# A change to a kernel

A Trainium2 kernel in Tile. Each change is traced through the code before it is run; then its result is given, and at the end why.

## The inputs

From the reference program:

~~~python
D_MODEL = 1024
BATCH = 1
SEQ = 1024
DEPTH = 2
GRID_W = 64
CTX_LEN = 256
EPS = 1e-6
N_MOD = 6
RET_HEADS = 4
RET_DK = 128
RET_DV = 128
RET_CHUNK = 128
ROPE_BASE = 10000.0
FNET_GROUPS = 4
FNET_CH = 128
DN_HEADS = 4
DN_DK = 128
DN_DV = 128
DN_CHUNK = 64
DN_CONV = 3
SGU_GROUPS = 4
SGU_CH = 128
SGU_CHUNK = 128
MOE_GROUPS = 4
MOE_EXP_PER_GROUP = 8
MOE_EXPERTS = MOE_GROUPS * MOE_EXP_PER_GROUP
MOE_TOP_K = 2
MOE_HIDDEN = 512
MOE_BLOCK = 128
RET_QK = RET_HEADS * RET_DK
RET_V = RET_HEADS * RET_DV
FNET_W = FNET_GROUPS * FNET_CH
E_K = RET_QK
E_V = 2 * RET_QK
E_G = 2 * RET_QK + RET_V
E_F = 2 * RET_QK + 2 * RET_V
EVEN_IN = E_F + FNET_W
EVEN_MIX = RET_V + FNET_W
DN_QK = DN_HEADS * DN_DK
DN_V = DN_HEADS * DN_DV
SGU_W = SGU_GROUPS * SGU_CH
O_K = DN_QK
O_V = 2 * DN_QK
O_Z = 2 * DN_QK + DN_V
O_A = O_Z + DN_V
O_U = O_A + 4 * DN_HEADS
O_S = O_U + SGU_W
ODD_IN = O_S + SGU_W
ODD_MIX = DN_V + SGU_W
kernel_name = 'hybrid_prefix_diffusion_block'
F32 = jnp.float32
~~~

The reference program's inputs, by name, type and shape:

~~~text
x: float32 [1, 1024, 1024]
c: float32 [1, 1024]
ctx: float32 [1, 256, 1024]
c_ctx: float32 [1024]
norm1_w: float32 [2, 1024]
norm2_w: float32 [2, 1024]
ada_w: float32 [2, 1024, 6144]
ada_b: float32 [2, 6144]
even_w_in: float32 [1, 1024, 2560]
ret_decay_logit: float32 [1, 2, 4]
ret_gn_w: float32 [1, 512]
even_w_out: float32 [1, 1024, 1024]
odd_w_in: float32 [1, 1024, 3088]
dn_conv_w: float32 [1, 3, 1536]
dn_a_log: float32 [1, 2, 4]
dn_dt_bias: float32 [1, 2, 4]
dn_norm_w: float32 [1, 128]
sgu_w: float32 [1, 4, 128, 128]
sgu_b: float32 [1, 4, 128]
odd_w_out: float32 [1, 1024, 1024]
router_g_w: float32 [2, 1024, 4]
router_g_b: float32 [2, 4]
router_e_w: float32 [2, 1024, 32]
router_e_b: float32 [2, 32]
moe_w_gate: float32 [2, 32, 1024, 512]
moe_w_up: float32 [2, 32, 1024, 512]
moe_w_down: float32 [2, 32, 512, 1024]
final_norm_w: float32 [1024]
~~~

## The kernel

This version passes the check below. Parts that the changes do not touch are left out, as marked.

~~~python
import math
from contextlib import ExitStack
import numpy as np
import concourse.bass as bass
import concourse.tile as tile
from concourse import mybir
F32 = mybir.dt.float32
F32R = mybir.dt.float32r
BF16 = mybir.dt.bfloat16
F16 = mybir.dt.float16
I32 = mybir.dt.int32
AF = mybir.ActivationFunctionType
OP = mybir.AluOpType
AX = mybir.AxisListType
PSUM = bass.MemoryType.PSUM
DRAM = bass.MemoryType.DRAM
P = 128
D = 1024
KD = D // P
NCTX = 256
NLAT = 1024
NTOK = NCTX + NLAT
# ... lines 23 to 29 stand in the diff
    inv = np.power(np.float32(10000.0), -(np.arange(32, dtype=np.float32)) / np.float32(32)).astype(np.float32)
    row = (t // 64).astype(np.float32)
    col = (t % 64).astype(np.float32)
    ang = np.concatenate([row[:, None] * inv, col[:, None] * inv], -1).astype(np.float32).astype(np.float64)
    cs, sn = np.cos(ang).T.astype(np.float32), np.sin(ang).T.astype(np.float32)
    c["rope_c"] = np.concatenate([cs, cs], 0)
    c["rope_s"] = np.concatenate([sn, -sn], 0)
    k = np.arange(128)
    th = 2 * np.pi * ((k[:, None] * k[None, :]) % 128) / 128
    nrm = 2.0 ** -8.5
    c["ch_cs"] = (np.concatenate([np.cos(th), -np.sin(th)], 1) * nrm).astype(np.float32)
    p = (np.arange(8)[:, None] + 8 * np.arange(128)[None, :])
    th = 2 * np.pi * ((k[:, None, None] * p[None]) % 1024) / 1024
    c["tok_cs"] = np.stack([np.cos(th), np.sin(th)], 2).astype(np.float32).reshape(128, -1)
    p = (np.arange(2)[:, None] + 2 * np.arange(128)[None, :])
    th = 2 * np.pi * ((k[:, None, None] * p[None]) % 256) / 256
    c["tokc_cs"] = (2 * np.stack([np.cos(th), np.sin(th)], 2)).astype(np.float32).reshape(128, -1)
    c["ident"] = np.eye(128, dtype=np.float32)
    i = np.arange(128)
    c["dist"] = np.abs(i[:, None] - i[None, :]).astype(np.float32)
    c["pos"] = np.stack([127.0 - i, i, np.zeros(128), np.zeros(128)], 1).astype(np.float32)
    c["row1"] = np.tile(np.concatenate([i + 1.0, 128.0 - i])[None], (128, 1)).astype(np.float32)
    c["tri_s"] = (i[:, None] < i[None, :]).astype(np.float32)
    c["tri_ui"] = (i[:, None] <= i[None, :]).astype(np.float32)
    c["tri_li"] = (i[:, None] >= i[None, :]).astype(np.float32)
    mk = []
    for l in range(7):
        b = 1 << l
        blk = (i[:, None] // (2 * b)) == (i[None, :] // (2 * b))
        odd = (i // b) % 2 == 1
        low = blk & odd[:, None] & ~odd[None, :]
        if l == 0:
            mk += [(np.eye(128) - low) / 4096, (np.eye(128) - low.T) / 4096]
        else:
            mk += [(np.eye(128) - low)[:, ~odd] / 4096, (np.eye(128) - low.T)[:, odd] / 4096]
    c["lvl"] = np.concatenate(mk, 1).astype(np.float32)
    c["far"] = np.concatenate([np.where(i[:, None] <= i[None, :], 0.0, -1e30), np.where(i[:, None] >= i[None, :], 0.0, -1e30)], 1).astype(np.float32)
    c["desc"] = np.tile((8.0 - np.arange(8))[None], (128, 1)).astype(np.float32)
    c["iota"] = np.tile(np.arange(128)[None], (128, 1)).astype(np.float32)
    tv = [list(range(10)), [n - 2 for n in ORDER1] + [0, 0]]
    c["tokv"] = np.concatenate([2.0 * (np.array(x)[None] * 128 + i[:, None]) + 1 for x in tv], 1).astype(np.float32)
    return c
CONSTS = host_consts()
class InOrder:
    def __init__(self, emit, engine):
        self.emit, self.engine, self.last = emit, engine, None
    def __getattr__(self, name):
        def call(*a, **k):
            r = getattr(self.engine, name)(*a, **k)
            if self.last is not None:
                self.emit.after(r, self.last)
            self.last = r
            return r
        return call
class Ordered:
    def __init__(self, emit, nc):
        self.tensor, self.vector, self.scalar = [InOrder(emit, e) for e in (nc.tensor, nc.vector, nc.scalar)]
        self.gpsimd, self.sync = nc.gpsimd, nc.sync
class Emit:
    def __init__(self, tc, t, out, dbg=None):
        self.tc, self.nc, self.t, self.out = tc, tc.nc, t, out
        self.dbg = dbg or {}
    def copy_act(self, out, in_, scale=1.0):
        self.nc.scalar.activation(out, in_, AF.Copy, scale=scale)
    def rsqrt(self, pool, x, n, name, scale=1.0, eps=EPS):
        v = self.nc.vector
        xe = pool.tile([P, n], F32, name=name + "_x", tag=name + "_x")
        xh = pool.tile([P, n], F32, name=name + "_h", tag=name + "_h")
        y = pool.tile([P, n], F32, name=name + "_y", tag=name + "_y")
        s = pool.tile([P, n], F32, name=name + "_s", tag=name + "_s")
        si = pool.tile([P, n], I32, name=name + "_i", tag=name + "_i")
        v.tensor_scalar(out=xe, in0=x, scalar1=scale, scalar2=eps, op0=OP.mult, op1=OP.add)
        v.tensor_scalar(out=xh, in0=xe, scalar1=-0.5, scalar2=None, op0=OP.mult)
        v.tensor_scalar(out=si, in0=xe.bitcast(I32), scalar1=1, scalar2=None, op0=OP.logical_shift_right)
        v.tensor_scalar(out=y.bitcast(I32), in0=si, scalar1=-1.0, scalar2=float(0x5F3759DF), op0=OP.mult, op1=OP.add)
        for _ in range(3):
            v.tensor_tensor(out=s, in0=y, in1=y, op=OP.mult)
            v.tensor_tensor(out=s, in0=s, in1=xh, op=OP.mult)
            v.scalar_tensor_tensor(out=y, in0=s, scalar=1.5, in1=y, op0=OP.add, op1=OP.mult)
        return y
    def after(self, inst, other):
        self.tc.add_manual_dep(inst.ins, other.ins.name, mybir.DependencyInfo(mybir.DependencyClass.NoSync, mybir.DependencyReason.DATA), reason="order")
    def split(self, pool, raw, shape, name, after=None):
# ... lines 113 to 336 left out
    def inproj0(self, st, hT, W, wsp, sg, ps, bg, pool):
# ... lines 338 to 358 left out
        for u, (s, b) in enumerate(units):
            what, ch = seq[s]
            t0, n = BLKS[b]
            if b == 0:
                if what == "k" and ch == 0:
# ... lines 364 to 367 left out
                if what == "q" and ch == 0:
                    ret = self.ret_begin(ps)
                if ch % 2 == 0:
                    pieces = self.wpiece(wsp, W, cols[what] + ch * P)
                w[s] = next(pieces)
                if what == "f":
# ... lines 374 to 378 left out
            if what == "f":
                nc.scalar.activation(ft[ch][:, t0:t0 + n], acc[:, 0:n], AF.Copy)
            else:
                self.evac0(what, ch, b, t0, n, acc, sg, rope)
# ... lines 383 to 393 left out
    def evac0(self, what, ch, b, t0, n, acc, sg, rope):
        nc = self.nc
        e = sg.tile([P, 512], F32, name="e", tag="e")
        dst = {"q": self.qT_d, "k": self.kT_d, "g": self.gT_d}[what]
        if what in "qk" and b > 0:
# ... lines 399 to 404 left out
        else:
            nc.scalar.activation(e[:, 0:n], acc[:, 0:n], AF.Silu if what == "g" else AF.Copy)
# ... lines 407 to 722 left out
    def route_part(self, ps, a, n, tag):
# ... lines 724 to 789 left out
        Bs = [sm(P) for _ in range(2 if n == 1 else 3)]
# ... lines 791 to 897 left out
    def moe(self, layer, t0, tail=None):
# ... lines 899 to 905 left out
        with ExitStack() as st:
# ... lines 907 to 989 left out
            def first(e):
                ahead(10)
                w = [have.pop(0) for _ in range(6)]
# ... lines 993 to 1004 left out
            for e in range(32):
                nxt = first(e + 1) if e < 31 else None
                if e > 0:
                    next(over, 0)
# ... lines 1009 to 1062 left out
    def layer1(self):
# ... lines 1064 to 1081 left out
        with ExitStack() as s1:
# ... lines 1083 to 1107 left out
            self.wo.update(self.load_wout(None, t["odd_w_out"][0], self.wsc, (3, 2), wo_at))
            mm, hh = self.mm, {}
            for i in range(10):
                if 0 < i < 8:
                    while self.steps < 7 + i // 2:
                        next(self.chain)
                    mm[i] = self.dn_out(self.co, ps, ORDER1[i])
                if 0 < i < 9:
                    hh[i - 1] = self.outproj(1, wk, ps, ORDER1[i - 1], *mm.pop(i - 1), self.wo)
                if i > 1:
                    self.router(1, wk, ps, i - 2, *hh.pop(i - 2))
                    if i - 2 in (2, 5, 7):
                        self.route_part(ps, *{2: (0, 3, "c0"), 5: (3, 3, "c0"), 7: (6, 2, "c1")}[i - 2])
            ckst.close()
    def delta_chain(self, ck, ps):
        S = [ck.tile([P, 4, P], F32, name=f"S{d}", bufs=1) for d in range(2)]
        self.OF = {}
        o0, o1 = list(range(10)), [1, 0] + list(range(9, 1, -1))
        for j in range(10):
            self.steps = j
            gens = [self.dn_chunk(ck, ps, o[j], d, S[d], j) for d, o in enumerate((o0, o1))]
            while gens:
                gens = [g for g in gens if next(g, 0) is None]
                if gens:
                    yield
            self.steps = j + 1
            yield
    def combine(self, wk, i):
        nc = self.nc
        v = nc.vector
        x = wk.tile([P, D], F32, name="x", tag="x", bufs=3)
        y = wk.tile([P, 2, D], F32, name="y2", tag="y2")
        r0 = i * P
        nc.sync.dma_start(y, self.y2_d[2 * r0:2 * r0 + 2 * P, :].rearrange("(p k) d -> p k d", k=2))
        if i in (0, 2):
            self.G2 = self.bcast(wk, self.mod_row(0, 1 if i < 2 else 0, 5), "G2")
        nc.sync.dma_start(x, self.x1_d[r0:r0 + P, :])
        (v if i == 0 else nc.gpsimd).tensor_tensor(out=y[:, 0], in0=y[:, 0], in1=y[:, 1], op=OP.add)
        v.tensor_tensor(out=y[:, 0], in0=y[:, 0], in1=self.G2, op=OP.mult)
        v.tensor_tensor(out=x, in0=x, in1=y[:, 0], op=OP.add)
        if i >= 2:
            nc.gpsimd.dma_start(self.x2_d[r0:r0 + P, :], x)
        ss = wk.tile([P, 1], F32, name="ss", tag="ss")
        xn = wk.tile([P, D], F32, name="xn", tag="xn", bufs=3)
        nc.scalar.activation(xn, x, AF.Square, accum_out=ss)
        r = self.rsqrt(wk, ss, 1, "nr", scale=1.0 / D)
        nc.scalar.activation(xn, x, AF.Copy, scale=r)
        return xn
    def inproj_s(self, sg, ps, i, hT):
        nc = self.nc
        v = nc.vector
        b, o = self.place(i)
        if i == 1:
            acc = ps.tile([P, 512], F32, name="acc", tag="acc", bufs=3)
            w = self.ws[1]
            for k in range(KD):
                self.mm3(acc[0:16, 0:256], w[0][:, k, 248:264], w[1][:, k, 248:264], hT[0][0][:, k, :], hT[0][1][:, k, :], k == 0, k == KD - 1)
            ac = sg.tile([16, 256], F32, name="ac", tag="e")
            nc.scalar.activation(ac, acc[0:16, 0:256], AF.Copy)
            tp = ps.tile([P, 2, 16], F32, name="tp", tag="tp", bufs=2)
            for j in range(2):
                self.nc.tensor.transpose(tp[:, j, :], ac[:, j * P:(j + 1) * P], self.ident[0:16, 0:16])
            v.tensor_copy(self.abt[:, 0:2, :], tp)
        if i < 2:
            return
        s = sg.tile([P, 512], F32, name="s", tag="e")
        for half, w in enumerate(self.ws):
            acc = ps.tile([P, 512], F32, name="acc", tag="acc", bufs=3)
            for k in range(KD):
                self.mm3(acc[:, 0:264], hT[b][0][:, k, o:o + P], hT[b][1][:, k, o:o + P], w[0][:, k, :], w[1][:, k, :], k == 0, k == KD - 1)
            n = 264 if half == 0 else 248
            nc.scalar.activation(s[:, half * 264:half * 264 + n], acc[:, 0:n], AF.Gelu)
            if half:
                v.tensor_copy(self.abt[:, i, :], acc[:, 248:264])
        nc.gpsimd.dma_start(self.s_d[i * P:(i + 1) * P, :], s)
        s6 = sg.tile([P, 4, 6], F32, name="s6", tag="s6")
        for g in range(4):
            v.bn_stats(out=s6[:, g, :], in_=s[:, g * P:(g + 1) * P])
            v.bn_aggr(out=self.smv[:, i - 2, g, :], in_=s6[:, g, :])
    def sgu(self, sg, ps, i, wsT, sb):
# ... lines 1188 to 1194 stand in the diff
        yield
        tp = ps.tile([P, 4, P], F32, name="tp", tag="tp", bufs=2)
        for g in range(4):
# ... lines 1198 to 1205 stand in the diff
        W = t["odd_w_in"][0]
        cw = cp.tile([P, 12, 3], F32, name="cw")
        for j in range(3):
            nc.sync.dma_start(cw[:, :, j], t["dn_conv_w"][0, j:j + 1, :].rearrange("a (b p) -> p (a b)", p=P))
        pst, gst = ExitStack(), ExitStack()
        nw = self.cst.tile([P, 1], F32, name="dnw")
        nc.sync.dma_start(nw, t["dn_norm_w"].rearrange("a p -> p a"))
        self.wo, self.wsc = {}, [nw] * 4 + [None] * 4
        gp = self.sp = pool(gst, name="gp", bufs=1)
        dp = pool(gst, name="dp", bufs=3)
        wsT = cp.tile([P, 4, P], F32, name="wsT")
        sb = cp.tile([P, 4, P], F32, name="sb")
        nc.sync.dma_start(sb, t["sgu_b"].rearrange("a g p -> a (g p)").to_broadcast([P, 512]).rearrange("q (g p) -> q g p", g=4))
        order = (0, 1, 9, 2, 8, 3, 7, 4, 6, 5)
        nc = self.nc = Ordered(self, nc)
        v = nc.vector
        now, live = [0], []
        def start(g, every=1):
            live.append((g, every, now[0]))
# ... lines 1225 to 1231 stand in the diff
            yield from self.dn_gates(gp, ps)
            var = gp.tile([P, 32], F32, name="var")
            v.tensor_copy(var.rearrange("p (i g) -> p i g", g=4), self.smv[:, :, :, 1])
            r = self.rsqrt(gp, var, 32, "sr")
            v.tensor_copy(self.smv[:, :, :, 1], r.rearrange("p (i g) -> p i g", g=4))
            for i in range(0, 10, 3):
                yield from self.dn_decay(dp, order[i:i + 3])
        def preps():
            g = [self.dn_prep(pp, ps, n, 8 if i else 2) for i, n in enumerate(order)]
            k = 0
            while g:
                for x in [x for i, x in enumerate(g[:3]) if k >= 11 * (i + 10 - len(g)) - (6 if i + 10 - len(g) else 0)]:
                    if next(x, 0) == 0:
                        g.remove(x)
# ... lines 1246 to 1252 stand in the diff
            r = raw.tile([P, KD, P], F32, name="raw1", tag="raw1")
            nc.sync.dma_start(r, W[:, c0:c0 + P].rearrange("(k p) c -> p k c", p=P))
            w[s] = self.wring.tile([P, 2112], F32R, name="wr", tag="raw")[:, 0:2048].rearrange("p (s k c) -> p s k c", s=2, k=KD)
            for _ in range(4):
                yield
            nc.scalar.activation(w[s][:, 0], r, AF.Copy)
            yield
            for k in (0, 4):
                v.tensor_tensor(out=w[s][:, 1, k:k + 4], in0=r[:, k:k + 4], in1=w[s][:, 0, k:k + 4].bitcast(F32), op=OP.subtract)
                yield
        w = {}
        names = [(what, ch) for what in "kvqzu" for ch in range(4)]
        units = [(s, b) for s in range(18) for b in range(3) if b or s < 8] + [(s, b) for b in (1, 2) for s in (18, 19)]
        for s in range(2):
            for _ in piece(s):
                pass
        gate = gates()
        start(gate)
        for s, b in units:
            if s + 2 not in w and s + 2 < 20:
                start(piece(s + 2))
            what, ch = names[s]
            conv = {"k": 4, "v": 8, "q": 0}.get(what)
            if (what, ch, b) == ("v", 0, 0):
                for _ in gate:
                    pass
                gst.close()
                pp = self.sp = pool(pst, name="pp1", bufs=1)
# ... lines 1281 to 1287 stand in the diff
                self.chain = self.delta_chain(ck, ps)
            if (what, ch, b) == ("z", CHAIN0, 1):
                for _ in prep:
                    pass
                pst.close()
# ... lines 1293 to 1298 stand in the diff
                self.mm3(acc[:, 0:n], w[s][:, 0, k, :], w[s][:, 1, k, :], hT[b][0][:, k, :], hT[b][1][:, k, :], k == 0, k == KD - 1)
                if k in ((2, 5, 7) if b == 0 else (1, 2, 3, 5, 6, 7)):
                    beat()
            if conv is None:
                e = sg.tile([P, 512], F32, name="e", tag="e")
                nc.scalar.activation(e, acc, AF.Silu if what == "z" else AF.Gelu)
                nc.gpsimd.dma_start((self.zT_d if what == "z" else self.uT_d)[ch * P:(ch + 1) * P, t0:t0 + n], e)
            else:
                start(self.conv1(sg, ps, what, ch, b, n, conv, cw, acc))
            if s == 19:
                self.wo.update(self.load_wout(None, t["odd_w_out"][0], self.wsc, [(1,), (0,)][b - 1], wo_at))
            if s == 18 and b == 2:
                self.mm = {0: self.dn_out(self.co, ps, ORDER1[0])}
        self.nc = tc.nc
    def conv1(self, sg, ps, what, ch, b, n, conv, cw, acc):
        nc = self.nc
        v = nc.vector
        L = NCTX if b == 0 else NLAT
        if b < 2:
            self.xr = sg.tile([P, NLAT + 2], F32, name="xr", tag="xr")
            v.memset(self.xr[:, 0:1], 0.0)
            v.memset(self.xr[:, L + 1:L + 2], 0.0)
        xr = self.xr
        o = 1 + (512 if b == 2 else 0)
        nc.scalar.activation(xr[:, o:o + n], acc[:, 0:n], AF.Copy)
        if b == 1:
            return
        yield
        y = sg.tile([P, NLAT], F32, name="cy", tag="cy")[:, 0:L]
        c = conv + ch
        nc.scalar.activation(y, xr[:, 1:L + 1], AF.Copy, scale=cw[:, c, 1:2])
        yield
        v.scalar_tensor_tensor(out=y, in0=xr[:, 0:L], scalar=cw[:, c, 0:1], in1=y, op0=OP.mult, op1=OP.add)
        yield
# ... lines 1333 to 1339 stand in the diff
            for j in range(0, L // P, 4):
                m = min(4, L // P - j)
                tp = ps.tile([P, 4, P], F32, name="tp", tag="tp", bufs=2)
                for q in range(m):
                    nc.tensor.transpose(tp[:, q, :], yt[:, j + q, :], self.ident)
                nc.scalar.activation(yt[:, j:j + m], tp[:, 0:m], AF.Copy)
                yield
            nc.gpsimd.dma_start(self.v_d[g0:g0 + L, ch * P:(ch + 1) * P].rearrange("(m p) c -> p m c", p=P), yt)
# ... lines 1348 to 1354 stand in the diff
            nc.tensor.matmul(p[:, m:m + 1], lhsT=xr[:, m * P:(m + 1) * P], rhs=self.one, start=True, stop=True)
        s = self.rq if what == "q" else self.rk1
        n0 = 0 if what == "q" else g0 // P
        v.tensor_copy(s[:, n0:n0 + L // P, ch], p[:, 0:L // P])
        if ch == 3:
            yield
            f = s[:, n0:n0 + L // P].rearrange("p m h -> p (m h)")
            v.tensor_copy(f, self.rsqrt(self.sp, f, L // 32, f"qr{b}"))
    def gate_weights(self, sg, ps, wsT):
        nc = self.nc
        wsr = sg.tile([P, 4, P], F32, name="e", tag="e")
        nc.sync.dma_start(wsr, self.t["sgu_w"][0].rearrange("g p q -> p g q"))
        yield
        yield
        yield
        yield
        tp = ps.tile([P, 4, P], F32, name="tp", tag="tp", bufs=2)
        for g in range(4):
            self.nc.tensor.transpose(tp[:, g, :], wsr[:, g, :], self.ident)
        nc.scalar.activation(wsT, tp, AF.Copy)
    def dn_gates(self, gp, ps):
        nc, t = self.nc, self.t
        v = nc.vector
        rt = self.rt
        al = gp.tile([P, 8], F32, name="al")
        dt = gp.tile([P, 8], F32, name="dtb")
        nc.sync.dma_start(al, t["dn_a_log"].rearrange("a d h -> a (d h)").to_broadcast([P, 8]))
        nc.sync.dma_start(dt, t["dn_dt_bias"].rearrange("a d h -> a (d h)").to_broadcast([P, 8]))
        tri = gp.tile([P, 3, P], F32, name="tri3")
        nc.sync.dma_start(tri[:, 0], t["k_tri_ui"])
        nc.sync.dma_start(tri[:, 1], t["k_tri_li"])
        v.memset(tri[:, 2], 1.0)
        self.far = gp.tile([P, 2, P], F32, name="far")
        nc.sync.dma_start(self.far, t["k_far"].rearrange("p (d c) -> p d c", d=2))
        def T(name, pool=gp):
            return pool.tile([P, 10, 8], F32, name=name)
        x, u, gl = T("gx_"), T("gu_"), T("gl_")
        self.beta, self.G, self.eg, self.et, self.el, self.neg = [T(n, rt) for n in ("dbeta", "dG", "deg", "det", "del", "dneg")]
        bc = lambda a: a[:, None, :].to_broadcast([P, 10, 8])
        nc.scalar.activation(al, al, AF.Exp)
        v.tensor_scalar(out=al, in0=al, scalar1=-1.0, scalar2=None, op0=OP.mult)
        v.tensor_tensor(out=x, in0=self.abt[:, :, 0:8], in1=bc(dt), op=OP.add)
        v.scalar_tensor_tensor(out=u, in0=x, scalar=-1.0, in1=x, op0=OP.mult, op1=OP.max)
        nc.scalar.activation(u, u, AF.Exp, scale=-1.0)
        nc.scalar.activation(self.beta, self.abt[:, :, 8:16], AF.Exp, scale=-1.0)
        nc.scalar.activation(u, u, AF.Ln, bias=1.0)
        v.tensor_scalar(out=x, in0=x, scalar1=0.0, scalar2=None, op0=OP.max)
        v.tensor_tensor(out=x, in0=x, in1=u, op=OP.add)
        v.tensor_tensor(out=gl, in0=x, in1=bc(al), op=OP.mult)
        v.tensor_scalar(out=self.beta, in0=self.beta, scalar1=1.0, scalar2=None, op0=OP.add)
        v.reciprocal(self.beta, self.beta)
        for _ in range(6):
            yield
        g = ps.tile([P, 2, 10, 8], F32, name="gps", tag="tp", bufs=2)
        for d in range(2):
            self.nc.tensor.matmul(g[:, 0, :, 4 * d:4 * d + 4], lhsT=tri[:, d], rhs=gl[:, :, 4 * d:4 * d + 4], start=True, stop=True)
        self.nc.tensor.matmul(g[:, 1], lhsT=tri[:, 2], rhs=gl, start=True, stop=True)
        v.tensor_copy(self.G, g[:, 0])
        nc.scalar.activation(self.eg, g[:, 0], AF.Exp)
        nc.scalar.activation(self.el, g[:, 1], AF.Exp)
        v.tensor_tensor(out=x, in0=g[:, 1], in1=self.G, op=OP.subtract)
        nc.scalar.activation(self.et, x, AF.Exp)
        v.tensor_scalar(out=self.neg, in0=self.eg, scalar1=-1.0, scalar2=None, op0=OP.mult)
        yield
        yield
        tp = ps.tile([80, P], F32, name="gtp", tag="tp", bufs=2)
        self.nc.tensor.transpose(tp, self.G.rearrange("p a b -> p (a b)"), self.ident)
        rw = gp.tile([80, P], F32, name="rw_")
        v.tensor_copy(rw, tp)
        nc.gpsimd.dma_start(self.row_d, rw)
        yield
    def dn_decay(self, dp, chunks):
        nc = self.nc
        gs = []
        for n in chunks:
            g = dp.tile([P, 8, P], F32, name="dec", tag="dec")
            src = self.row_d[n * 8:n * 8 + 8, :].rearrange("(a r) c -> a (r c)", a=1)
            nc.sync.dma_start(g.rearrange("p h c -> p (h c)"), src.to_broadcast([P, 1024]))
            gs.append(g)
        for _ in range(5):
# ... lines 1435 to 1442 left out
        for _ in range(3):
# ... lines 1444 to 1460 left out
    def dn_prep(self, pp, ps, n, lead):
# ... lines 1462 to 1471 left out
        for _ in range(lead):
# ... lines 1473 to 1688 left out
~~~

## The check

Each version is built for the chip and then run in the instruction-level simulator with its race detector on. The run must end, and the outputs must be finite and agree with the reference within bounds. A version can fail by a data race, a semaphore race, a deadlock, NaN or inf, wrong values, a read of memory that it has not written, or a refusal by the build. The simulator fills memory that was never written with NaN and refuses most reads of bytes that still belong to an earlier tile. Tile gives a tile its slot at its first write; tiles of one tag take their slots in the order in which the code first writes them, while other ready work may be reordered; a deadlock over slots is found when the kernel is built. The race detector takes semaphore waits and drains, with what follows from them, as order. Queue order serves between TensorE's matmuls and transposes, except in the row-tile case below; on another engine it does not order a compute instruction's write after an earlier compute instruction's read, whatever the distance. It also counts as data races, when nothing orders them, two engines on one PSUM bank and 32-partition quadrant, reads included; two matmuls from different row tiles of one tiling mode into one bank and quadrant; and two Pool instructions in which different Q7 cores both read or both write the same 16 partitions, the cores being counted from each operand's start partition. A wait on an engine's compute instruction covers its earlier compute instructions. Most reads of SBUF or PSUM bytes last written under another tensor's name are refused, padding included.

## Change 1, to the kernel above

~~~diff
--- before.py
+++ after.py
@@ -23,7 +23,7 @@
 EPS = 1e-6
 BLKS = [(0, 256), (256, 512), (768, 512)]
 ORDER1 = [5, 6, 4, 7, 3, 8, 2, 9]
-CHAIN0, CHAIN = 1, 3
+CHAIN0, CHAIN = 1, 2.7
 def host_consts():
     c = {}
     t = np.arange(NLAT)
@@ -1188,7 +1188,7 @@
         nc = self.nc
         v = nc.vector
         s = self.flat(sg, self.s_d[i * P:(i + 1) * P, :], "e")
-        for _ in range(6):
+        for _ in range(5):
             yield
         for g in range(4):
             v.tensor_scalar(out=s[:, g, :], in0=s[:, g, :], scalar1=self.smv[:, i - 2, g, 0:1], scalar2=self.smv[:, i - 2, g, 1:2], op0=OP.subtract, op1=OP.mult)
@@ -1198,8 +1198,8 @@
             self.nc.tensor.matmul(tp[:, g, :], lhsT=s[:, g, :], rhs=wsT[:, g, :], start=True, stop=True)
         v.tensor_tensor(out=s, in0=tp, in1=sb, op=OP.add)
         nc.gpsimd.dma_start(self.gsT_d.rearrange("(g p) t -> p g t", p=P)[:, :, i * P:(i + 1) * P], s)
-        for _ in range(5):
-            yield
+        yield
+        yield
     def inproj1(self, hT, raw, cp, sg, ps, pool, h0st, ckst, wo_at):
         tc, nc, t = self.tc, self.nc, self.t
         v = nc.vector
@@ -1225,7 +1225,8 @@
         def beat():
             now[0] += 1
             for x in list(live):
-                if (now[0] - x[2]) % x[1] == 0 and next(x[0], 0) == 0:
+                n = now[0] - x[2]
+                if int(n / x[1]) > int((n - 1) / x[1]) and next(x[0], 0) == 0:
                     live.remove(x)
         def gates():
             yield from self.gate_weights(sg, ps, wsT)
@@ -1246,7 +1247,7 @@
                 k += 1
                 yield
         def sgus():
-            for n in range(2, 10):
+            for n in ORDER1:
                 yield from self.sgu(sg, ps, n, wsT, sb)
         def piece(s):
             c0 = (512, 1024, 0, 1536, 2064)[s // 4] + s % 4 * P
@@ -1281,7 +1282,6 @@
                 self.dn_prep_begin(pp, sg)
                 prep = preps()
                 live.insert(0, (prep, 1, now[0]))
-                start(sgus())
             if (what, ch, b) == ("q", 0, 1):
                 h0st.close()
                 ck = pool(ckst, name="ck", bufs=2, side="right")
@@ -1293,6 +1293,7 @@
                 self.ofp = pool(ckst, name="of", bufs=1, side="right")
                 self.co = pool(ckst, name="co", bufs=1, side="right")
                 start(self.chain, CHAIN)
+                start(sgus())
             t0, n = BLKS[b]
             acc = ps.tile([P, 512], F32, name="acc", tag="acc", bufs=3)
             for k in range(KD):
@@ -1333,7 +1334,8 @@
         v.scalar_tensor_tensor(out=y, in0=xr[:, 2:L + 2], scalar=cw[:, c, 2:3], in1=y, op0=OP.mult, op1=OP.add)
         yield
         nc.scalar.activation(y, y, AF.Silu)
-        yield
+        for _ in range(3 if what == "v" else 1):
+            yield
         g0 = 0 if b == 0 else NCTX
         if what == "v":
             yt = y.rearrange("p (m c) -> p m c", c=P)
@@ -1348,7 +1350,7 @@
             return
         nc.gpsimd.dma_start((self.kT_d if what == "k" else self.qT_d)[ch * P:(ch + 1) * P, g0:g0 + L], y)
         nc.scalar.activation(xr[:, 0:L], y, AF.Square)
-        for _ in range(6 if what == "k" else 2):
+        for _ in range(6 if what == "k" else 3):
             yield
         p = ps.tile([P, 8], F32, name="qn", tag="tp", bufs=2)
         for m in range(L // P):
~~~

### Trace

1. The hunks in order.
   - `CHAIN` goes from 3 to 2.7; it is a Python number passed to `start(self.chain, CHAIN)`.
   - `sgu`: the lead yields go from 6 to 5 and the trailing yields from 5 to 2. This touches `s` (tag "e" of `sg`), `tp` (tag "tp", 2 PSUM buffers) and `gsT_d`.
   - `beat`: the modulo test becomes an integer-crossing test.
   - `sgus`: the order 2..9 becomes `ORDER1`.
   - `start(sgus())` moves from the ("v",0,0) block to the ("z",CHAIN0,1) block.
   - `conv1`: the yields after Silu become 3 for "v"; the q yields before `qn` go from 2 to 3.

2. Does the new beat test equal the old one for period 1? With x[1]=1, int(n) > int(n-1) holds for every n≥1. A generator inserted during a beat is not in the copied list, and its first visit has n=1. For 2.7, int(n/2.7) rises at n=3, 6, 9, 11, 14, 17, 19. At n=27 floating division gives about 10, and a rounding down would only shift that step to n=28. Since n/2.7 grows by 0.37 per beat, no step is lost. The test holds.

3. Does `ORDER1` cover every chunk? [5,6,4,7,3,8,2,9] is a permutation of 2..9. `self.smv[:, i - 2, g, ...]` takes 0..7. `s_d` rows and `gsT_d` columns are disjoint per i, so only order changes.

4. Does `sgus` finish before its results are read? Beats after the start are counted from `units`. The first part holds s 0..7 with 3 blocks (24 units) and s 8..17 with 2 (20 units), then (18,1),(19,1),(18,2),(19,2). Names put z at s=12..15 and u at 16..19, so ("z",1,1) is s=13, b=1. Units from there are s=13..17 at two each, 10, plus 4, giving 14. Each has b>0 and 6 beats, so 84 beats.

5. One `sgu` yields 5+1+2=8 times. Eight chunks make 64 yields, plus a last resume: 65 beats, below 84. Under the old counts 12×8=96 would not have fitted, which explains the shortened waits. The generator ends inside the loop, at about beat 65, in the eleventh unit.

6. Does `dn_out` at s=18, b=2 read `gsT_d` or the SGU result early? That unit is index 12 of 14 from the start; 78 beats have run by its end, so all `sgu` code is already emitted. `outproj` comes later in `layer1`. DRAM reads follow those writes in program order, and Tile derives the dependency.

7. Do `wsT`, `sb`, `smv` still live? `wsT` and `sb` are in `cp`; `smv` is finalised in `gates`, exhausted at ("v",0,0). `sgu` uses no tile of `pp`, `gp` or the raw pools in its lines. `pst.close()` precedes the new start and `sgu` takes only `sg` and `ps`. The lifetime of `cp` is set in lines left out, but it serves `conv1` through `cw` only up to q, so printed lines do not show whether it is closed before `inproj1` returns; no close of it stands inside this function.

8. Can tag "e" of `sg` deadlock? The slot is taken at the DMA inside `self.flat`, whose body is left out. `s` is held over 5+1 beats, until the `gsT_d` store. Meanwhile each z or u unit allocates one "e" after its 6 matmul beats. Engine order comes from `InOrder`: each instruction on vector and scalar follows the earlier one emitted. An activation writing `e` needs a slot freed by an earlier tile's store. Suppose slot count 2: `s` for chunk A, then e1, then e2 may want A's slot. A's readers are vector and tensor instructions emitted within 6 beats of the load, and at most one unit end falls in any 6 beats, so e2 comes after A's store in code order. With 1 slot, e1 would wait on A's later vector work, emitted after e1 on other engines. The old code had longer holds with the same interleaving (6+1 beats), so two unit ends could fall between; the new holds are shorter.

9. Does `tp` with 2 buffers suffer? `sgu` writes `tp` by matmul and reads it in the same resume, so no hold spans a yield. In `conv1` the transposes and the evacuation also share a resume, and `qn` likewise. PSUM bank sharing with `dn_chunk` is Tile's to order; four start=True matmuls in one bank use disjoint columns and accumulate nothing, which the Trainium skill's PSUM page allows.

10. Do longer `conv1` lives break the reuse of `cy` and `xr`? For v, units at b>0 beat 6 times and at b=0 3 times. For v at b=2, resumes: the first runs to the first yield during its b=2 start's first beat; L=1024 then needs about 1+1+1+1+3 resumes plus 2 for transposes, roughly 9. For the next ch, b=0 brings 3 beats, then a new `xr` and `cy` are written. `y` of the old ch is held to beat 9 or so.

11. Next `cy` first write: the b=0 conv starts after 3 beats, resumes twice more, so beat 5. Old v transposes come at beats 8 and 9, on tensor and scalar, after the new `cy` scalar write. With two or more `cy` buffers this is free; the third tile (b=2, after 3+6+6 beats) comes later.12. Step 8 needs a correction. Under the old start at v, `sgus` ran 97 beats from ("v",0,0), over v (4×15=60) and q (4×12=48), so it ended before z; the overlap of `s` with z and u tiles is new. The bufs count of `sg` is left out. With two slots the order of step 8 closes: one unit end per six-beat hold. The same overlap is new for `tp` against `dn_chunk`, whose body is not printed.

13. Are q norms ready before `pst.close()`? The last q unit is (11,2); then z0 gives 12 beats before `pst.close()`. `qn` comes at resume 8 and the `self.sp` rsqrt at 9, inside 12. The v path ends by about beat 9, long before z. Against `xr` reuse, k already waits 6 yields with the same tag, longer than q's 3.

14. Does 2.7 starve `dn_out`? Chunk 5 needs forward step 6 and backward index 6, so steps≥7. By the end of s=18, b=2 the chain has 28 resumes against 26 before, so its state is only further on.

15. The riskiest new access is `s` under tag "e" beside z and u tiles; its six-beat life against one `e` per six beats closes it for two slots. The remaining doubt is slot deadlock in unprinted lines. The forecast is a pass.

Verdict before the run: it passes the check (chance of passing: 80 in 100).

### Result

The version passed the check.

## Why change 1 passed

A near version produced NaN or inf:

~~~text
NonfiniteError: gsT1_d_12441 has 65536 nan elements, 100%
~~~

From that version to this one:

~~~diff
--- before.py
+++ after.py
@@ -1189,5 +1189,5 @@
         v = nc.vector
         s = self.flat(sg, self.s_d[i * P:(i + 1) * P, :], "e")
-        for _ in range(6):
+        for _ in range(5):
             yield
         for g in range(4):
@@ -1199,6 +1199,6 @@
         v.tensor_tensor(out=s, in0=tp, in1=sb, op=OP.add)
         nc.gpsimd.dma_start(self.gsT_d.rearrange("(g p) t -> p g t", p=P)[:, :, i * P:(i + 1) * P], s)
-        for _ in range(5):
-            yield
+        yield
+        yield
     def inproj1(self, hT, raw, cp, sg, ps, pool, h0st, ckst, wo_at):
         tc, nc, t = self.tc, self.nc, self.t
@@ -1248,5 +1248,5 @@
                 yield
         def sgus():
-            for n in range(2, 10):
+            for n in ORDER1:
                 yield from self.sgu(sg, ps, n, wsT, sb)
         def piece(s):
~~~

The place most likely to break is the beat budget of `sgus`. The change starts it at ("z",CHAIN0,1), and nothing printed drains it as `for _ in prep: pass` drains `prep`. From that start 14 units remain, each with 6 beats: 84 beats.

In the passing version one `sgu` yields 5+1+2 = 8 times. Its store to `gsT_d` comes on its resume 7, so the eighth chunk stores on resume 7·8+7 = 63, inside 84.

The near version yields 6+1+5 = 12 times and stores on resume 8, so the eighth chunk needs 7·12+8 = 92. The seventh stores at 80 and the eighth is never emitted. With `range(2, 10)` the missing chunk is 9. Its part of `gsT_d` is 512 rows by 128 columns = 65536 elements, exactly the count in the message, all NaN because the simulator fills unwritten memory with NaN.

Either shortened wait would be enough by count: the lead alone gives 7·11+7 = 84, the tail alone 7·9+8 = 71 (not run). The new order changes neither the count nor the last chunk, which is 9 in both `range(2, 10)` and `ORDER1`. The deciding rule comes from the code: a generator that `beat` stops resuming, and that nothing else resumes or drains, emits nothing more.

On a chip. No chip run of this version is shown, and a pass in the simulator leaves that open.

The trace in hindsight. Steps 4 and 5 decided it: 84 beats, 65 resumes, and the finding that 96 "would not have fitted", which is the near version's fault.

Step 13 is false: "`qn` comes at resume 8 and the `self.sp` rsqrt at 9". Those are the old numbers. Five yields come before the store, then three, so `qn` is at resume 9 and rsqrt at 10, still inside 12 beats.

Step 12 rightly corrected step 8. Steps 8 and 12 assumed two slots for tag "e", whose count is left out, and `dn_chunk` is not printed. The build and run settle those doubts about slots and `tp`, as well as the unprinted lifetime of `cp` in step 7.

To carry over. When a beat-driven generator is started later and nothing drains it, count the beats left in the loop and compare them with the resume on which its last item makes its store.
